# Transformer block: latent attention, bidirectional linear recurrence, gated merge, feed-forward network

A Trainium2 kernel in Tile, and a series of changes to it. Each change is traced through the code, then its result is given.

The kernel normalises 1024 tokens and 256 context rows, then computes latent projections, a recurrence in both directions, eight-head attention, a gated merge and a feed-forward part, passing most results between the parts through DRAM tiles. Most large products split each operand into an F32R high part and a low rest, and `product` sums three matmuls per chunk in PSUM. Attention walks 32 rows (eight heads by four chunks of 256 queries). It subtracts a maximum taken over all 1280 keys, forms exponentials on Activation, and works through 480 `project` units of the recurrence output between score and value matmuls. Tile supplies the semaphores and the slots of each tag; within attention `tc.manual_schedule` keeps PE, Activation, DVE and Pool in the order of the code.

## The inputs

The reference program's inputs, by name, type and shape:

~~~text
x: float32 [1, 1024, 1024]
c: float32 [1, 1024]
ctx: float32 [1, 256, 1024]
c_ctx: float32 [1024]
w_mod: float32 [1, 1024, 6144]
b_mod: float32 [1, 6144]
norm1_g: float32 [1, 1024]
w_in: float32 [1, 1024, 5280]
b_gate: float32 [1, 2048]
q_norm_g: float32 [1, 384]
kv_norm_g: float32 [1, 256]
w_uq: float32 [1, 384, 768]
w_ukv: float32 [1, 256, 1024]
w_o_attn: float32 [1, 512, 1024]
lru_conv_w: float32 [1, 4, 1280]
lru_conv_b: float32 [1, 1280]
lru_w_a: float32 [1, 2, 10, 128, 128]
lru_b_a: float32 [1, 2, 1280]
lru_w_x: float32 [1, 2, 10, 128, 128]
lru_b_x: float32 [1, 2, 1280]
lru_lambda: float32 [1, 2, 1280]
w_o_lru: float32 [1, 1280, 1024]
w_out: float32 [1, 1024, 1024]
norm2_g: float32 [1, 1024]
w_up: float32 [1, 1024, 5632]
ffn_conv_w: float32 [1, 3, 2816]
ffn_conv_b: float32 [1, 2816]
w_down: float32 [1, 2816, 1024]
final_g: float32 [1024]
~~~

## The kernel

This version passes the check below. Parts that the changes do not touch are left out, as marked.

~~~python
from contextlib import ExitStack
import numpy as np
import concourse.bass as bass
import concourse.tile as tile
from concourse import bass_isa, mybir
from concourse.masks import make_identity
F32 = mybir.dt.float32
F32R = mybir.dt.float32r
AF = mybir.ActivationFunctionType
OP = mybir.AluOpType
PSUM = bass.MemoryType.PSUM
RED = bass_isa.ReduceOp
P = 128
D = 1024
T = 1024
C = 256
A = T + C
KT = D // P
H = 8
QK = 96
NOPE = 64
VD = 64
QL = 384
KVL = 256
W = 1280
NB = W // P
F = 2816
NF = F // P
GW = 64
EPS = 1e-6
SCALE = QK ** -0.5
SEGS = ((0, 512), (512, 512), (1024, 256))
M_KV, M_Q, M_XB, M_YB, M_GL = 0, 2, 5, 15, 25
_VECS = [
# ... lines 35 to 38 left out
_VOFF = {}
# ... lines 40 to 43 left out
NV = _n
class Block:
    def __init__(self, tc, a, out, dump=None, stop=99):
        self.tc, self.nc, self.a, self.out = tc, tc.nc, a, out
        self.dump = dump
        self.stop = stop
        self.uid = 0
    def name(self, s):
        self.uid += 1
        return f"{s}_{self.uid}"
    def split(self, src, hi, lo):
        self.nc.scalar.activation(hi, src, AF.Copy)
        self.nc.vector.tensor_tensor(lo, src, hi.bitcast(F32), op=OP.subtract)
    def fetch(self, src, n=D):
        raw = self.wp.tile([P, D], F32, tag="wraw", bufs=3, name=self.name("wraw"))
        self.nc.sync.dma_start(raw[:, :n], src)
        return raw
    def ahead(self, by=3000):
        return self.tc.high_priority(by)
    def load_w(self, src, n=D, raw=None):
        with self.ahead():
            return self._load_w(src, n, raw)
    def _load_w(self, src, n, raw):
        raw = self.fetch(src, n) if raw is None else raw
        hi = self.wp.tile([P, D], F32R, tag="whi", bufs=self.spare, name=self.name("whi"))
        lo = self.wp.tile([P, D], F32R, tag="wlo", bufs=self.spare, name=self.name("wlo"))
        self.split(raw[:, :n], hi[:, :n], lo[:, :n])
        return hi, lo
    def product(self, outs, wts, nk):
        nc = self.nc
        for k in range(nk):
            for j, (wp, rp) in enumerate(((0, 0), (0, 1), (1, 0))):
                for ps, rhs in outs:
                    nc.tensor.matmul(ps, wts(k, wp), rhs(k, rp),
                                     start=(k == 0 and j == 0), stop=(k == nk - 1 and j == 2))
    def vec(self, key, j=0):
        o, _ = _VOFF[key]
        return self.vecs[:, o + j:o + j + 1]
    def run(self):
        tc, nc, a = self.tc, self.nc, self.a
        dt = lambda s, n: tc.dram_tile(s, F32, name=n)
        self.qn_d = [dt([P, 2, T], f"qnd{j}") for j in range(4)]
        self.qr_d = [dt([P, 2, T], f"qrd{j}") for j in range(2)]
        self.k_d = [dt([P, 2, A], f"kd{j}") for j in range(4)]
        self.kr_d = dt([32, 2, A], "krd")
        self.v_d = [dt([P, 2, H, P], f"vd{b}") for b in range(A // P // 2)]
        self.lru_d = [dt([P, 2, T], f"lrud{n}") for n in range(NB)]
        self.gl_d = [dt([P, T], f"gld{n}") for n in range(16)]
        self.yb_d = [dt([P, T], f"ybd{n}") for n in range(KT)]
        self.x2_d = [dt([P, D], f"x2d{n}") for n in range(T // P)]
        self.sum_d = [dt([1, T], f"sumd{h}") for h in range(H - 1)]
        self.inv_d = [dt([1, T], f"invd{h}") for h in range(H - 1)]
        self.mod_d = [dt([1, D], f"modd{n}") for n in range(4)]
        self.ao_d = [dt([P, T], f"aod{n}") for n in range(4)]
        with ExitStack() as ctx:
            pool = lambda n, **k: tc.tile_pool(name=n, bufs=1, reuse_waits="tile", **k)
# ... lines 100 to 103 left out
            self.vecs = cp.tile([P, NV], F32, name="vecs")
            nc.sync.dma_start(self.vecs, a["vecs"])
            self.ident = cp.tile([P, P], F32, name="ident")
            make_identity(nc, self.ident)
            self.ones = cp.tile([P, 1], F32, name="ones")
            nc.vector.memset(self.ones, 1.0)
            self.eps = cp.tile([P, 1], F32, name="eps")
            nc.vector.memset(self.eps, EPS)
            with pool("h", side="right") as hp:
                self.big = lambda n, dt=F32R: hp.tile([P, T], dt, tag="big", bufs=2 * NB, name=n)
# ... lines 114 to 142 left out
    def hrhs(self, g):
        return lambda k, p: self.h[p][k][g]
    def start(self):
# ... lines 146 to 148 left out
        mod = cp.tile([P, 2, KT, 2], F32, name="mod1")
        amp = cp.tile([P, KT, 2], F32, name="amp1")
        cs = cp.tile([P, KT, 2], F32, name="cs")
# ... lines 152 to 155 left out
        with self.pool("st", side="right") as sp:
            wms, xs = [], []
            def mod_load(k):
                wms.append(sp.tile([P, KT, 2 * P], F32, tag="wm", bufs=4, name=f"wm{k}"))
                nc.sync.dma_start(wms[k], a["wmod1"][k])
            def row_load(t):
                xs.append(sp.tile([P, D], F32, tag="x", bufs=A // P, name=f"x{t}"))
                nc.sync.dma_start(xs[t], a["x"][t * P:(t + 1) * P, :] if t < T // P else a["ctx"][t * P - T:(t + 1) * P - T, :])
            def mod_chunk(k):
                zt = pp.tile([P, 3 * 512], F32, tag="z", bufs=2, name=f"modps{k}")
                ps, pt = zt[:2, :2 * P], zt[:, 512:516].rearrange("p (a b) -> p a b", a=2)
                for q in range(KT):
                    nc.tensor.matmul(ps, cs[:, q, :], wms[k][:, q, :], start=(q == 0), stop=(q == KT - 1))
                row = sp.tile([2, 2 * P], F32, tag="modrow", bufs=2, name=f"modrow{k}")
                nc.vector.tensor_copy(row, ps)
                for s in range(2):
                    nc.tensor.transpose(pt[:, s, :], row[:, s * P:(s + 1) * P], self.ident[:2, :2])
                nc.vector.tensor_scalar(mod[:, 0, k, :], pt[:, 0, :], self.vec("bsh1", k), None, op0=OP.add)
                nc.vector.tensor_scalar(mod[:, 1, k, :], pt[:, 1, :], self.vec("bsc1", k), 1.0, op0=OP.add, op1=OP.add)
                nc.vector.tensor_scalar(amp[:, k, :], mod[:, 1, k, :], self.vec("n1", k), None, op0=OP.mult)
            def rows(t):
                r = self.rowscale(sp, xs[t], self.stage("junk"))
                nc.vector.tensor_scalar(xs[t], xs[t], r, None, op0=OP.mult)
            def cols(g, k):
                c0, n = SEGS[g]
                j = 0 if g < 2 else 1
                ps = self.fp.tile([P, 512], F32, tag="f", bufs=2, name=f"tp{g}_{k}")
                for t in range(n // P):
                    nc.tensor.transpose(ps[:, t * P:(t + 1) * P], xs[c0 // P + t][:, k * P:(k + 1) * P], self.ident)
                self.modsplit(ps[:, :n], amp[:, k, j:j + 1], mod[:, 0, k, j:j + 1],
                              self.h[0][k][g], self.h[1][k][g], n)
# ... lines 187 to 200 left out
    def rowscale(self, pool, xt, junk):
        nc = self.nc
        ss = pool.tile([P, 1], F32, tag="ss", bufs=4, name=self.name("ss"))
        nc.scalar.activation(junk, xt, AF.Square, accum_out=ss)
        sd = pool.tile([P, 1], F32, tag="sd", bufs=4, name=self.name("sd"))
        nc.scalar.activation(sd, ss, AF.Sqrt, bias=self.eps, scale=1.0 / D)
        r = pool.tile([P, 1], F32, tag="rs", bufs=4, name=self.name("rs"))
        nc.vector.reciprocal(r, sd)
        return r
    def modsplit(self, ps, amp, sh, hi, lo, n):
        nc = self.nc
        tmp = self.stage("mtmp")
        nc.scalar.activation(tmp[:, :n], ps, AF.Identity, bias=sh, scale=amp)
        nc.vector.tensor_copy(hi, tmp[:, :n])
        nc.vector.tensor_tensor(lo, tmp[:, :n], hi.bitcast(F32), op=OP.subtract)
    def zproj(self, pp, m, nseg, raw=None):
        hi, lo = self.load_w(self.a["wz"][m], raw=raw)
        w = lambda k, p: (hi if p == 0 else lo)[:, k * P:(k + 1) * P]
        ps = pp.tile([P, 3 * 512], F32, tag="z", bufs=2, name=self.name("z"))
        outs = [(ps[:, c0:c0 + n], self.hrhs(g)) for g, (c0, n) in enumerate(SEGS[:nseg])]
        self.product(outs, w, KT)
        return ps
    def latent(self, sp, tag, j, nt, m, n, g_key, raw=None):
        nc = self.nc
        ps = self.zproj(self.pp, m + j, 3 if n == A else 2, raw)[:, :n]
        hi = sp.tile([P, n], F32R, tag=tag + "hi", bufs=nt, name=self.name(tag + "hi"))
        lo = sp.tile([P, n], F32R, tag=tag + "lo", bufs=nt, name=self.name(tag + "lo"))
        g = self.vec(g_key, j)
        nc.scalar.activation(hi, ps, AF.Copy, scale=g)
        nc.vector.scalar_tensor_tensor(lo, ps, g, hi.bitcast(F32), op0=OP.mult, op1=OP.subtract)
        s = sp.tile([P, A], F32, tag="sq", bufs=2, name=self.name("sq"))[:, :n]
        nc.scalar.activation(s, ps, AF.Square)
        return (hi, lo), s
    def norms(self, sp, sq, n, width):
        nc = self.nc
        m = n // P
        ps = self.fp.tile([P, 512], F32, tag="f", bufs=2, name=self.name("sums"))
        for j in range(m):
            nc.tensor.matmul(ps[:, j:j + 1], sq[:, j * P:(j + 1) * P], self.ones, start=True, stop=True)
        r = sp.tile([P, m], F32, name=self.name("r"))
        nc.scalar.activation(r, ps[:, :m], AF.Sqrt, bias=self.eps, scale=1.0 / width)
        nc.vector.reciprocal(r, r)
        ps = self.pp.tile([P, 3 * 512], F32, tag="z", bufs=2, name=self.name("norms"))
        for j in range(m):
            nc.tensor.matmul(ps[:, j * P:(j + 1) * P], r[:, j:j + 1].to_broadcast([P, P]), self.ident,
                             start=True, stop=True)
        rows = sp.tile([P, A], F32, tag="rb", bufs=1, name=self.name("rb"))[:, :n]
        nc.scalar.activation(rows, ps[:, :n], AF.Copy)
        return r, rows
    def latents(self):
        nc, a, pp = self.nc, self.a, self.pp
        half = A // 2
        with self.pool("lat") as sp:
            rings = ["stg"]
            def slot(i=[0]):
                i[0] += 1
                tag = rings[i[0] // 2 % len(rings)]
                return sp.tile([P, 2, half], F32R, tag=tag, bufs=2, name=self.name(tag))
            def store(src, dest, n, rows=P, by=None):
                for c0 in range(0, n, n // 2):
                    cut = slice(c0, c0 + n // 2)
                    x = src[:, cut]
                    if by is not None:
                        x = self.stage("nk")[:, :n // 2]
                        nc.vector.tensor_tensor(x, src[:, cut], by[:, cut], op=OP.mult)
                    st = slot()[:rows, :, :n // 2]
                    self.split(x, st[:, 0, :], st[:, 1, :])
                    nc.gpsimd.dma_start(dest[:, :, cut], st.bitcast(F32))
            kn, ks = zip(*[self.latent(sp, "k", j, 2, M_KV, A, "kvg", self.early[j]) for j in range(2)])
            nc.vector.tensor_tensor(ks[0], ks[0], ks[1], op=OP.add)
            cos = sp.tile([P, T], F32, name="cos")
            sin = sp.tile([P, T], F32, name="sin")
            nc.sync.dma_start(cos, a["cos"])
            nc.sync.dma_start(sin, a["sin"])
            rw = self.wp.tile([P, KT, 32], F32, tag="wraw", bufs=3, name="krraw")
            nc.sync.dma_start(rw, a["wkr"])
            rhl = self.wp.tile([P, KT, 96], F32R, tag="whi", bufs=self.spare, name="krw")
            nc.vector.memset(rhl[:, :, 64:96].bitcast(F32), 0.0)
            self.split(rw, rhl[:, :, 0:32], rhl[:, :, 32:64])
            ps = pp.tile([P, 3 * 512], F32, tag="z", bufs=2, name="krps")
            for k in range(KT):
                for p in range(2):
                    for g, (c0, n) in enumerate(SEGS):
                        nc.tensor.matmul(ps[:96, c0:c0 + n], rhl[:, k, :], self.hrhs(g)(k, p),
                                         start=(k == 0 and p == 0), stop=(k == KT - 1 and p == 1))
            kr = sp.tile([P, A], F32, tag="sq", bufs=2, name="kr")[:32]
            nc.scalar.activation(kr, ps[32:64, :A], AF.Copy)
            nc.vector.tensor_tensor(kr, kr, ps[0:32, :A], op=OP.add)
            self.rope(kr[:, :T], 32, cos, sin, self.stage("rot"))
            store(kr, self.kr_d, A, 32)
            kr_, kb = self.norms(sp, ks[0], A, KVL)
            uk = self.load_w(a["wuk"])
            qn, qs = [], None
            for j in range(4):
                if j < 3:
                    t, s = self.latent(sp, "q", j, 3, M_Q, T, "qg")
                    qn.append(t)
                    if qs is None:
                        qs = s
                    else:
                        nc.vector.tensor_tensor(qs, qs, s, op=OP.add)
                w = lambda k, p: uk[p][:, (2 * j + k) * P:(2 * j + k + 1) * P]
                ps = pp.tile([P, 3 * 512], F32, tag="z", bufs=2, name=self.name("z"))
                outs = [(ps[:, c0:c0 + n], lambda k, p, c0=c0, n=n: kn[k][p][:, c0:c0 + n]) for c0, n in SEGS]
                self.product(outs, w, 2)
                store(ps[:, :A], self.k_d[j], A, by=kb)
            uv = self.load_w(a["wuv"])
            for b in range(A // P // 2):
                zp = pp.tile([P, 3 * 512], F32, tag="z", bufs=2, name=self.name("vps"))
# ... lines 310 to 329 left out
            for i, j in enumerate((4, 0, 1, 5, 2, 3)):
# ... lines 331 to 333 left out
                ps = pp.tile([P, 3 * 512], F32, tag="z", bufs=2, name=self.name("z"))
# ... lines 335 to 343 left out
    def rope(self, z, n, cos, sin, sw):
        nc = self.nc
        nc.vector.stream_shuffle(sw[:n], z, [(i + 16) % 32 for i in range(32)])
        nc.vector.tensor_tensor(sw[:n], sw[:n], sin[:n], op=OP.mult)
        nc.vector.tensor_tensor(z, z, cos[:n], op=OP.mult)
        nc.vector.tensor_tensor(z, z, sw[:n], op=OP.add)
    def lru(self):
# ... lines 351 to 355 left out
        e = cp.tile([P, n2], F32, name="sp_e")
        z = cp.tile([P, n2], F32, name="sp_z")
        z2 = cp.tile([P, n2], F32, name="sp_z2")
        sp4 = cp.tile([P, n2], F32, name="sp4")
        sp8 = cp.tile([P, n2], F32, name="sp8")
# ... lines 361 to 376 left out
        with self.pool("lru") as sp:
            late = self.late_mod(sp)
            T5 = lambda tag, n, dt=F32, bufs=1: sp.tile([P, A], dt, tag=tag, bufs=bufs, name=self.name(n))
            for b in range(NB):
# ... lines 381 to 392 left out
                gy = sp.tile([P, T], F32, tag="gy", bufs=1, name=self.name("gy"))
                nc.scalar.activation(gy, ps[:, :T], AF.Gelu_apprx_tanh)
                graw = sp.tile([P, 4, P], F32, tag="graw", bufs=1, name=self.name("graw"))
                nc.sync.dma_start(graw, a["wg"][b])
                ghi = sp.tile([P, 4, P], F32R, tag="ghi", bufs=1, name=self.name("ghi"))
                glo = sp.tile([P, 4, P], F32R, tag="glo", bufs=1, name=self.name("glo"))
                self.split(graw, ghi, glo)
                st = []
                for d in range(2):
                    res = []
                    for x in range(2):
                        pg = pp.tile([P, 3 * 512], F32, tag="z", bufs=2, name=self.name("g"))
# ... lines 405 to 423 left out
                for d in range(2):
# ... lines 425 to 428 left out
                    if d == 0:
                        nc.vector.tensor_tensor_scan(s[:, cs], av[:, cs], u[:, cs], 0.0, op0=OP.mult, op1=OP.add)
                        nc.vector.tensor_tensor_scan(s[:, ls], av[:, ls], u[:, ls], s[:, A - 1:A], op0=OP.mult, op1=OP.add)
                    else:
                        nc.vector.tensor_tensor_scan(s[:, ::-1], av[:, ::-1], u[:, ::-1], 0.0, op0=OP.mult, op1=OP.add)
                    next(late, None)
                hf, hb = st[0][2], st[1][2]
                nc.vector.tensor_tensor(hf[:, :T], hf[:, :T], hb[:, :T], op=OP.add)
                nc.vector.tensor_tensor(gy, gy, hf[:, :T], op=OP.mult)
                so = sp.tile([P, 2, T], F32R, tag="lo", bufs=1, name=self.name("lruo"))
                self.split(gy, so[:, 0, :], so[:, 1, :])
                nc.gpsimd.dma_start(self.lru_d[b], so.bitcast(F32))
                self.fill(3 + (b + 1) * 9 // NB if b < NB - 1 else 16)
            for _ in late:
                pass
    def attention(self):
        tc, nc, a = self.tc, self.nc, self.a
        sp, pp = self.ap, self.app
        QC = 256
        NT = A // P
        N = H * (T // QC)
        B5 = range(NT // 2)
        neg = sp.tile([P, P], F32R, name="neg")
        nc.vector.memset(neg.bitcast(F32), -1.0 / 64)
        oacc = pp.tile([P, 2, QC], F32, name="oacc")
        kv = {}
        class Rows:
            pass
        def heads(h):
            kts, vts = [], []
            for b in B5:
                kt = sp.tile([QK, 2, 2 * P], F32R, tag="k", bufs=10, name=f"k{h}_{b}")
                cols = slice(2 * P * b, 2 * P * (b + 1))
                nc.sync.dma_start(kt[:NOPE].bitcast(F32), self.k_d[h // 2][NOPE * (h % 2):NOPE * (h % 2 + 1), :, cols])
                nc.sync.dma_start(kt[NOPE:].bitcast(F32), self.kr_d[:, :, cols])
                kts.append(kt)
            for b in B5:
                vt = sp.tile([P, 2, P], F32R, tag="v", bufs=10, name=f"v{h}_{b}")
                nc.sync.dma_start(vt.bitcast(F32), self.v_d[b][:, :, h, :])
                vts.append(vt)
            kv[h] = kts, vts
        def rows(i):
            r = Rows()
            r.i, r.h, r.c = i, i // (T // QC), i % (T // QC)
            r.e = r.h % 2
            if r.c == 0:
                heads(r.h)
            r.k, r.v = kv[r.h]
            r.q = sp.tile([QK, 2, QC], F32R, tag="q", bufs=3, name=f"q{i}")
            cols = slice(r.c * QC, (r.c + 1) * QC)
            nc.sync.dma_start(r.q[:NOPE].bitcast(F32), self.qn_d[r.h // 2][NOPE * r.e:NOPE * (r.e + 1), :, cols])
            nc.sync.dma_start(r.q[NOPE:].bitcast(F32), self.qr_d[r.h // 4][32 * (r.h % 4):32 * (r.h % 4 + 1), :, cols])
            r.mx = sp.tile([P, 2, QC], F32, tag="mx", bufs=1, name=f"mx{i}")
            r.s, r.p, r.ph, r.pl = [], [], [], []
            return r
        def score(r, b):
            s = pp.tile([P, 2, QC], F32, tag="s", bufs=5, name=f"s{r.i}_{b}")
            for j in range(2):
                for i, (kp, qp) in enumerate(((0, 0), (0, 1), (1, 0))):
                    nc.tensor.matmul(s[:, j, :], r.k[b][:, kp, j * P:(j + 1) * P], r.q[:, qp, :],
                                     start=(j == 0 and i == 0), stop=False, skip_group_check=True)
            r.s.append(s)
        def peak(r, b):
            if b == 0:
                nc.scalar.activation(r.mx, r.s[0], AF.Copy)
            else:
                nc.vector.tensor_tensor(r.mx, r.s[b], r.mx, op=OP.max)
        def peak_all(r):
            r.m = sp.tile([P, QC], F32, tag="m", bufs=2, name=f"m{r.i}")
            nc.vector.tensor_tensor(r.m, r.mx[:, 0, :], r.mx[:, 1, :], op=OP.max)
            nc.gpsimd.partition_all_reduce(r.m, r.m, P, RED.max)
        def peak_parts(r):
            r.mf = sp.tile([P, QC], F32R, tag="mf", bufs=2, name=f"mf{r.i}")
            nc.vector.tensor_copy(r.mf, r.m)
            nc.vector.tensor_tensor(r.mf[64:], r.m[64:], r.mf[64:].bitcast(F32), op=OP.subtract)
        def less_peak(r, b):
            nc.tensor.matmul(r.s[b], neg, r.mf.unsqueeze(1).to_broadcast([P, 2, QC]), start=False, stop=True,
                             skip_group_check=True)
        def weight(r, b):
            p = sp.tile([P, 2, QC], F32, tag="p", bufs=5, name=f"p{r.i}_{b}")
            nc.scalar.activation(p, r.s[b], AF.Exp, scale=SCALE)
            r.p.append(p)
        def upper(r, b):
            t = sp.tile([P, 2, QC], F32R, tag="ph", bufs=5, name=f"ph{r.i}_{b}")
            nc.scalar.activation(t, r.p[b], AF.Copy)
            r.ph.append(t)
        def lower(r, b):
            t = sp.tile([P, 2, QC], F32R, tag="pl", bufs=5, name=f"pl{r.i}_{b}")
            nc.vector.tensor_tensor(t, r.p[b], r.ph[b].bitcast(F32), op=OP.subtract)
            r.pl.append(t)
        def add_a(r):
            r.acc = sp.tile([P, 2, QC], F32, tag="acc", bufs=1, name=f"acc{r.i}")
            nc.vector.tensor_tensor(r.acc, r.p[0], r.p[1], op=OP.add)
        def add_b(r):
            r.acb = sp.tile([P, 2, QC], F32, tag="acb", bufs=1, name=f"acb{r.i}")
            nc.gpsimd.tensor_tensor(r.acb, r.p[2], r.p[3], op=OP.add)
            nc.gpsimd.tensor_tensor(r.acb, r.acb, r.p[4], op=OP.add)
        def add_all(r):
            nc.vector.tensor_tensor(r.acc, r.acc, r.acb, op=OP.add)
            r.sm = sp.tile([P, QC], F32, tag="sm", bufs=2, name=f"sm{r.i}")
            nc.vector.tensor_tensor(r.sm, r.acc[:, 0, :], r.acc[:, 1, :], op=OP.add)
            nc.gpsimd.partition_all_reduce(r.sm, r.sm, P, RED.add)
            if r.h < H - 1:
                nc.sync.dma_start(self.sum_d[r.h][:, r.c * QC:(r.c + 1) * QC], r.sm[0:1])
        def value(r, b):
            r.o = oacc[:, r.i % 2, :]
            for j in range(2):
                for i, pt in enumerate((r.ph, r.pl)):
                    nc.tensor.matmul(r.o, r.v[b][:, j, :], pt[b][:, j, :],
                                     start=(b == 0 and j == 0 and i == 0), stop=(b == NT // 2 - 1 and j == 1 and i == 1),
                                     skip_group_check=True)
        def out_a(r):
            r.own, oth = slice(64 * r.e, 64 * r.e + 64), slice(64 - 64 * r.e, 128 - 64 * r.e)
            r.ao = sp.tile([P, QC], F32, tag="ao", bufs=2, name=f"ao{r.i}")
            nc.scalar.activation(r.ao[r.own], r.o[oth], AF.Copy)
        def out_b(r):
            o = r.ao[r.own]
            nc.vector.tensor_tensor(o, r.o[r.own], o, op=OP.add)
            if r.h < H - 1:
                nc.sync.dma_start(self.ao_d[r.h // 2][r.own, r.c * QC:(r.c + 1) * QC], o)
        def divide(r):
            cols = slice(r.c * QC, (r.c + 1) * QC)
            o = r.ao[r.own]
            nc.vector.reciprocal(r.sm[r.own], r.sm[r.own])
            if r.i < N - 1:
                nc.vector.tensor_tensor(o, o, r.sm[r.own], op=OP.mult)
                nc.gpsimd.dma_start(self.ao_d[r.h // 2][r.own, cols], o)
            else:
                nc.vector.tensor_tensor(raw[r.h // 2][r.own, cols], o, r.sm[r.own], op=OP.mult)
        def invert(r):
            if r.h < H - 1 and r.c == T // QC - 1:
                spread = lambda d: d.rearrange("o (p q) -> (o p) q", p=P)
                rs = sp.tile([P, T // P], F32, tag="rs", bufs=2, name=f"rs{r.h}")
                nc.sync.dma_start(rs, spread(self.sum_d[r.h]))
                nc.vector.reciprocal(rs, rs)
                nc.sync.dma_start(spread(self.inv_d[r.h]), rs)
        raw, inv = [], []
        def outputs_load():
            for j in range(4):
                raw.append(self.big(f"raw{j}", F32))
                inv.append(self.big(f"inv{j}", F32))
            for j in range(4):
                if j < 3:
                    nc.sync.dma_start(raw[j], self.ao_d[j])
                else:
                    nc.sync.dma_start(raw[j][:VD], self.ao_d[j][:VD])
                for e in range(2 if j < 3 else 1):
                    nc.sync.dma_start(inv[j][VD * e:VD * (e + 1)], self.inv_d[2 * j + e].to_broadcast([VD, T]))
            self.at = [(self.big(f"ah{j}"), self.big(f"al{j}")) for j in range(4)]
        def outputs(j):
            n = P if j < 3 else VD
            nc.vector.tensor_tensor(raw[j][:n], raw[j][:n], inv[j][:n], op=OP.mult)
        FIRST, LAST = 1, N - 0.5
        upto = lambda x: min(max(0, int(KT * 60 * (x - FIRST) / (LAST - FIRST))), KT * 60)
        lt, raws, parts, hold = self.lt, {}, {}, {}
        def project_f(m, j):
            if m < KT:
                raws[m, j] = self.fetch(a["wol"][m][:, 5 * P * j:5 * P * (j + 1)], 5 * P)
        def project_w(m, j):
            parts[m, j] = self._load_w(None, 5 * P, raws.pop((m, j)))
            project_f(m + 1, j)
        def project(u):
            m, v, q = u // 60, u // 15 % 4, u % 15
            j, g = v // 2, (v in (1, 2)) ^ (m % 2)
            if u % 60 == 0:
                hold["gb"] = self.stage("gb")
                nc.sync.dma_start(hold["gb"], self.gl_d[KT + m])
                hold["st"] = self.stage("yb")
            if j == 0 and q == 0:
                hold[g] = self.fp.tile([P, 512], F32, tag="f", bufs=2, name=f"f{u}")
            f = hold[g]
            hi, lo = parts[m, j]
            k, (wp, rp) = q // 3, ((0, 0), (0, 1), (1, 0))[q % 3]
            nc.tensor.matmul(f, (hi, lo)[wp][:, k * P:(k + 1) * P], lt[5 * j + k][rp][:, g * 512:(g + 1) * 512],
                             start=(j == 0 and q == 0), stop=(j == 1 and q == 14))
            if q < 14:
                return
            if j == 1:
                cut = slice(g * 512, (g + 1) * 512)
                d, gb = hold["st"][:, cut], hold["gb"][:, cut]
                after.append(lambda: nc.scalar.activation(d, f, AF.Copy))
                after.append(lambda: nc.gpsimd.tensor_tensor(d, d, gb, op=OP.mult))
            if v == 3:
                st = hold["st"]
                after.append(lambda: nc.gpsimd.dma_start(self.yb_d[m], st))
            if v % 2 == 1 and m + 1 < KT:
                after.append(lambda: project_w(m + 1, j))
        after = []
        share = lambda x, y: [project(u) for u in range(upto(x), upto(y))]
        with tc.manual_schedule(engines={mybir.EngineType.PE, mybir.EngineType.Activation, mybir.EngineType.DVE,
                                         mybir.EngineType.Pool}):
            cur = rows(0)
            def recurrence(lo, hi):
                for n in range(lo, hi):
                    for p in range(2):
                        t = self.lt[n][p] = self.big(f"l{n}_{p}")
                        tc.keep_in_program_order(nc.sync.dma_start(t.bitcast(F32), self.lru_d[n][:, p, :]))
            recurrence(0, 2)
            for b in B5:
                score(cur, b)
                peak(cur, b)
            project_f(0, 0)
            project_f(0, 1)
            project_w(0, 0)
            peak_all(cur)
            project_w(0, 1)
            peak_parts(cur)
            old = None
            waiting = []
            for i in range(N):
                new = rows(i + 1) if i + 1 < N else None
                if i < 3:
                    recurrence((2, 5, 8)[i], (5, 8, NB)[i])
                for b in B5:
                    less_peak(cur, b)
                if old is not None:
                    add_all(old)
                    out_b(old)
                    waiting.append(old)
                for b in (0, 1, 2):
                    weight(cur, b)
                if new is not None:
                    score(new, 0)
                    peak(new, 0)
                for b in (3, 4):
                    weight(cur, b)
                if new is not None:
                    for b in B5[1:]:
                        score(new, b)
                        peak(new, b)
                add_b(cur)
                if new is not None:
                    peak_all(new)
                for b in B5:
                    upper(cur, b)
                    lower(cur, b)
                while after:
                    after.pop(0)()
                share(i, i + 1)
                for b in B5:
                    value(cur, b)
                if new is not None:
                    peak_parts(new)
                if i == N - 1:
                    outputs(2)
                    outputs(3)
                add_a(cur)
                out_a(cur)
                if old is not None and old.h == H - 1:
                    divide(old)
                if len(waiting) > 1:
                    invert(waiting.pop(0))
                old, cur = cur, new
                if i == N - 3:
                    outputs_load()
                if i == N - 2:
                    outputs(0)
                    outputs(1)
            while after:
                after.pop(0)()
            add_all(old)
            nc.gpsimd.dma_start(raw[3][VD:, :T - QC], self.ao_d[3][VD:, :T - QC])
            out_b(old)
            for j in range(3):
                self.split(raw[j], *self.at[j])
            divide(old)
            self.split(raw[3], *self.at[3])
    def stage(self, n):
        return self.wp.tile([P, T], F32, tag="st", bufs=2, name=self.name(n))
    def fill(self, upto):
        nc = self.nc
        for m in range(self.gl_next, upto):
            hi, lo = self.load_w(self.a["wz"][M_GL + m])
            st = self.stage("gst")
            for g in range(2):
                ps = self.fp.tile([P, 512], F32, tag="f", bufs=2, name=self.name("f"))
                self.product([(ps, self.hrhs(g))], lambda k, p: (hi if p == 0 else lo)[:, k * P:(k + 1) * P], KT)
                nc.scalar.activation(st[:, g * 512:(g + 1) * 512], ps, AF.Sigmoid,
                                     bias=self.vec("bga" if m < 8 else "bgb", m % 8))
            nc.gpsimd.dma_start(self.gl_d[m], st)
        self.gl_next = max(upto, self.gl_next)
    def late_mod(self, sp):
        nc, a, tc = self.nc, self.a, self.tc
        for v in range(4):
            acc = sp.tile([P, D], F32, tag="macc", bufs=2, name=f"macc{v}")
            for k in range(KT):
                w = sp.tile([P, D], F32, tag="mw", bufs=2, name=f"mw{v}_{k}")
# ... lines 716 to 723 left out
            bm = sp.tile([P, D], F32, tag="mw", bufs=2, name=f"bm{v}")[:1]
# ... lines 725 to 727 left out
    def merge(self):
        tc, nc, a = self.tc, self.nc, self.a
        pp = self.dpp
        m2 = lambda dt, n: self.mp.tile([P, KT, 512], dt, tag="m2", bufs=4, name=n)
        self.g1r, self.g2r = (self.mp.tile([P, D], F32, name=f"g{v}r") for v in range(2))
        with self.pool("mrg", side="right") as sp:
            ld = lambda n: sp.tile([P, D], F32, tag="ld", bufs=4, name=n)
# ... lines 735 to 739 left out
            self.late = self.mp.tile([P, 2 * KT], F32, name="mod2")
            for v in (1, 2):
                nc.gpsimd.dma_start(self.late[:, (v - 1) * KT:v * KT], self.mod_d[v].rearrange("o (k p) -> p (o k)", p=P))
            mg = [m2(F32, f"mg{g}") for g in range(2)]
            for m in range(KT):
                hi, lo = self.load_w(a["woa"][m], 4 * P, None if m else first)
                ps = pp.tile([P, T], F32, tag="z", bufs=3, name=f"ya{m}")
                outs = [(ps[:, c0:c0 + n], lambda k, p, c0=c0, n=n: at[k][p][:, c0:c0 + n]) for c0, n in SEGS[:2]]
                self.product(outs, lambda k, p: (hi if p == 0 else lo)[:, k * P:(k + 1) * P], 4)
                ga, yb = ld(f"ga{m}"), ld(f"yb{m}")
                nc.sync.dma_start(ga, self.gl_d[m])
                nc.sync.dma_start(yb, self.yb_d[m])
                nc.vector.tensor_tensor(ga, ga, ps, op=OP.mult)
                for g in range(2):
                    c = slice(g * 512, (g + 1) * 512)
                    nc.vector.tensor_tensor(mg[g][:, m, :], ga[:, c], yb[:, c], op=OP.add)
            wt = []
            for k in range(KT):
                raw = self.fetch(a["wout"][k])
                ts = (self.big(f"woh{k}"), self.big(f"wol{k}"))
                self.split(raw, *ts)
                wt.append(ts)
            o = _VOFF["n2"][0]
            amp = self.cp.tile([P, KT], F32, name="amp2")
            nc.vector.scalar_tensor_tensor(amp, self.late[:, KT:], 1.0, self.vecs[:, o:o + KT], op0=OP.add, op1=OP.mult)
            self.h2 = []
            for g in range(2):
                xs = []
                for t4 in range(4):
                    t = 4 * g + t4
                    ms = [self.wp.tile([P, KT, P], F32R, tag=("whi", "wlo")[p], bufs=self.spare, name=f"ms{p}_{t}") for p in range(2)]
                    for k0, k1 in ((0, 4), (4, 7), (7, 8)) if t == 0 else ((0, 8),):
                        self.split(mg[g][:, k0:k1, t4 * P:(t4 + 1) * P], *[m[:, k0:k1, :] for m in ms])
                    xt = ld(f"xt{t}") if g else self.big(f"xt{t}", F32)
                    nc.sync.dma_start(xt, a["x"][t * P:(t + 1) * P, :])
                    ps = pp.tile([P, D], F32, tag="z", bufs=3, name=f"yo{t}")
                    outs = [(ps[:, c0:c0 + n], lambda k, p, c0=c0, n=n: wt[k][p][:, c0:c0 + n]) for c0, n in SEGS[:2]]
                    self.product(outs, lambda k, p: ms[p][:, k, :], KT)
                    tmp = self.stage("gy")
                    nc.vector.tensor_tensor(tmp, ps, self.g1r, op=OP.mult)
                    nc.vector.tensor_tensor(xt, xt, tmp, op=OP.add)
                    nc.gpsimd.dma_start(self.x2_d[t], xt)
                    r = self.rowscale(self.wp, xt, self.stage("junk"))
                    nc.vector.tensor_scalar(xt, xt, r, None, op0=OP.mult)
                    xs.append(xt)
                hs = [m2(F32R, f"h2{p}_{g}") for p in range(2)]
                for k in range(KT):
                    ps = self.fp.tile([P, 512], F32, tag="f", bufs=2, name=f"tq{g}_{k}")
                    for t4 in range(4):
                        nc.tensor.transpose(ps[:, t4 * P:(t4 + 1) * P], xs[t4][:, k * P:(k + 1) * P], self.ident)
                    self.modsplit(ps, amp[:, k:k + 1], self.late[:, k:k + 1], hs[0][:, k, :], hs[1][:, k, :], 512)
                self.h2.append(hs)
    def ffn(self):
        tc, nc, a = self.tc, self.nc, self.a
        pp = self.dpp
        nt = T // P
        with self.pool("ffn", side="right") as sp:
            x2 = []
            for t in range(nt):
                xt = sp.tile([P, D], F32, name=f"x2_{t}")
# ... lines 800 to 804 left out
            def up(j, apart=False):
                hi, lo = self.load_w(a["wup"][j])
                ps = pp.tile([P, T], F32, tag="z", bufs=3, name=self.name("up"))
                outs = [(ps[:, c0:c0 + n], r) for c0, n, r in rhs]
                for o in [[x] for x in outs] if apart else [outs]:
                    self.product(o, lambda k, p: (hi if p == 0 else lo)[:, k * P:(k + 1) * P], KT)
                return ps
            G = 2
            for f0 in range(0, NF, G):
                acts, wds = [], []
                for f in range(f0, f0 + G):
# ... lines 816 to 824 left out
                    act = sp.tile([P, 2, T], F32R, tag="act", bufs=4, name=f"act{f}")
# ... lines 826 to 829 left out
                    wd = sp.tile([P, 2, D], F32R, tag="wd", bufs=4, name=f"wd{f}")
                    self.split(raw, wd[:, 0, :], wd[:, 1, :])
                    wds.append(wd)
                for t in range(nt):
                    for c0 in (0, 512):
                        ps = self.fp.tile([P, 512], F32, tag="f", bufs=2, name=self.name("dn"))
# ... lines 836 to 844 left out
def layout(i):
    f = np.ascontiguousarray
    def tiles(w):
        k, m = w.shape
        return f(w.reshape(k // P, P, m // P, P).transpose(2, 1, 0, 3))
    def col(v):
        return v.reshape(-1, P).T
# ... lines 852 to 878 left out
    def perdir(v):
        return v.reshape(2, NB, P).transpose(2, 1, 0).reshape(P, 2 * NB)
# ... lines 881 to 892 left out
    cid = np.tile(np.arange(GW), T // GW).astype(np.float32)
# ... lines 894 to 896 left out
    a["cos"] = f(np.tile(np.concatenate([cos, cos]), (4, 1)).astype(np.float32))
    a["sin"] = f(np.tile(np.concatenate([-sin, sin]), (4, 1)).astype(np.float32))
    return a
def kernel(**inputs):
    import concourse.bacc as bacc
    from concourse.bass_utils import run_bass_kernel_spmd
    arrays = layout({k: np.asarray(v) for k, v in inputs.items()})
    nc = bacc.Bacc("TRN2", target_bir_lowering=False, num_devices=1)
    aps = {k: nc.dram_tensor(f"in_{k}_dram", v.shape, F32, kind="ExternalInput").ap() for k, v in arrays.items()}
    out = nc.dram_tensor("out_0_dram", (T, D), F32, kind="ExternalOutput").ap()
    with tile.TileContext(nc) as tc:
        Block(tc, aps, out).run()
    r = run_bass_kernel_spmd(nc, [{f"in_{k}_dram": v for k, v in arrays.items()}], core_ids=[0])
    return r.results[0]["out_0_dram"].reshape(1, T, D)
~~~

## The check

Each version is built for the chip and then run in the instruction-level simulator with its race detector on. The run must end, and the outputs must be finite and agree with the reference within bounds. A version can fail by a data race (a PSUM bank conflict among them), a semaphore race, a deadlock, NaN or inf, wrong values, a read of memory that it has not written, or a refusal by the build. The simulator fills memory that was never written with NaN and refuses most reads of bytes that still belong to an earlier tile. Tile gives a tile its slot at its first write; tiles of one tag take their slots in the order in which the code first writes them, while other ready work may be reordered; a deadlock over slots is found when the kernel is built.

## Change 1, to the kernel above

~~~diff
--- before.py
+++ after.py
@@ -552,7 +552,7 @@
             nc.vector.reciprocal(r.sm[r.own], r.sm[r.own])
             if r.i < N - 1:
                 nc.vector.tensor_tensor(o, o, r.sm[r.own], op=OP.mult)
-                nc.gpsimd.dma_start(self.ao_d[r.h // 2][r.own, cols], o)
+                nc.sync.dma_start(self.ao_d[r.h // 2][r.own, cols], o)
             else:
                 nc.vector.tensor_tensor(raw[r.h // 2][r.own, cols], o, r.sm[r.own], op=OP.mult)
         def invert(r):
@@ -572,6 +572,7 @@
                     nc.sync.dma_start(raw[j], self.ao_d[j])
                 else:
                     nc.sync.dma_start(raw[j][:VD], self.ao_d[j][:VD])
+                    nc.sync.dma_start(raw[j][VD:, :T - QC], self.ao_d[j][VD:, :T - QC])
                 for e in range(2 if j < 3 else 1):
                     nc.sync.dma_start(inv[j][VD * e:VD * (e + 1)], self.inv_d[2 * j + e].to_broadcast([VD, T]))
             self.at = [(self.big(f"ah{j}"), self.big(f"al{j}")) for j in range(4)]
~~~

The change issues the `ao_d` store in `divide` from `nc.sync` instead of `nc.gpsimd`, and adds to `outputs_load` a load of `raw[3][VD:, :T - QC]` from `ao_d[3]`. Two things are to be checked: whether all columns of `ao_d[3][VD:, :T - QC]` have been stored when the added load reads them, and whether `raw[3][VD:]` holds the last head's divided values at the final `split`.

`divide` is the only writer of `ao_d[3][VD:]`: `out_b` stores only `if r.h < H - 1`, and head 7 is rows 28 to 31 of 32. Iteration i calls `divide(old)` for row i - 1. `outputs_load()` runs at the end of i = 29 (`i == N - 3`), when row 28 has stored columns 0:256. Rows 29 and 30 store 256:512 and 512:768 in iterations 30 and 31, so both stores follow the load in program order and Tile holds them behind it. The added load names 64 x 768 elements, and 64 x 512 of them have never been written.

The second place holds. `outputs(3)` touches only `raw[3][:VD]`. After the loop the gpsimd load rewrites columns 0:768 from the finished `ao_d[3]`, and `divide(old)` for row 31 writes 768:1024 before `self.split(raw[3], *self.at[3])`.

A chip would overwrite the early bytes unread, so only the simulator's rule is broken. The added load still reads NaN fill from `ao_d[3]`.

Verdict: it produces NaN or inf.

Result: the version produced NaN or inf.

~~~text
NonfiniteError: aod3_136 has 32768 nan elements, 66.66666666666666%
~~~

## Change 2, to the kernel above

~~~diff
--- before.py
+++ after.py
@@ -756,6 +756,7 @@
             wt = []
             for k in range(KT):
                 raw = self.fetch(a["wout"][k])
+                nc.vector.tensor_tensor(raw, raw, self.g1r, op=OP.mult)
                 ts = (self.big(f"woh{k}"), self.big(f"wol{k}"))
                 self.split(raw, *ts)
                 wt.append(ts)
@@ -768,8 +769,7 @@
                 for t4 in range(4):
                     t = 4 * g + t4
                     ms = [self.wp.tile([P, KT, P], F32R, tag=("whi", "wlo")[p], bufs=self.spare, name=f"ms{p}_{t}") for p in range(2)]
-                    for k0, k1 in ((0, 4), (4, 7), (7, 8)) if t == 0 else ((0, 8),):
-                        self.split(mg[g][:, k0:k1, t4 * P:(t4 + 1) * P], *[m[:, k0:k1, :] for m in ms])
+                    self.split(mg[g][:, :, t4 * P:(t4 + 1) * P], *ms)
                     xt = ld(f"xt{t}") if g else self.big(f"xt{t}", F32)
                     nc.sync.dma_start(xt, a["x"][t * P:(t + 1) * P, :])
                     ps = pp.tile([P, D], F32, tag="z", bufs=3, name=f"yo{t}")
~~~

The change multiplies each fetched `wout` tile by `g1r` before it is split, and splits `mg` for every row tile in one call. Two things are to be checked: whether `g1r` enters the value added to `xt` exactly once, and whether the single `split` fills both `ms` tiles with every element that the product reads.

The added line scales `raw`, the fetched [P, D] tile of `wout`, in place before `self.split(raw, *ts)`, so every `wt[k]` pair carries `g1r`. `self.product` takes `ms[p][:, k, :]` as the stationary and `wt[k][p][:, c0:c0 + n]` as the moving operand, so a column of `wt` becomes the same column of `ps`, and the factor is already in `ps`. The diff keeps `nc.vector.tensor_tensor(tmp, ps, self.g1r, op=OP.mult)`, and `tmp` is what is added to `xt`. The gate therefore enters twice, in all 8 row tiles and all 1024 columns.

For the split, `mg[g]` is [P, 8, 512] and `mg[g][:, :, t4 * P:(t4 + 1) * P]` is [P, 8, 128], the shape of each `ms` tile. One call writes the same eight k as the ranges 0:4, 4:7 and 7:8 did, so this place holds.

All values are written and ordered, but `xt` receives the branch weighted by the gate a second time, and `x2_d` and `h2` inherit the error.

Verdict: it gives wrong values.

Result: the version gave wrong values.

~~~text
output 0 (1, 1024, 1024): relative error 1.384e+00 (under 2e-2 is asked for); farthest at (0, 507, 444): 11.767459869384766 for -3.904262065887451
~~~

## Change 3, to the kernel above

This one passes the check and is taken as given; later changes start from it.

~~~diff
--- before.py
+++ after.py
@@ -471,22 +471,22 @@
             r = Rows()
             r.i, r.h, r.c = i, i // (T // QC), i % (T // QC)
             r.e = r.h % 2
-            if r.c == 0:
-                heads(r.h)
+            if i == 0 or r.c == 2 and r.h < H - 1:
+                heads(r.h + (i > 0))
             r.k, r.v = kv[r.h]
-            r.q = sp.tile([QK, 2, QC], F32R, tag="q", bufs=3, name=f"q{i}")
+            r.q = sp.tile([QK + 1, 2, QC], F32R, tag="q", bufs=3, name=f"q{i}")
             cols = slice(r.c * QC, (r.c + 1) * QC)
             nc.sync.dma_start(r.q[:NOPE].bitcast(F32), self.qn_d[r.h // 2][NOPE * r.e:NOPE * (r.e + 1), :, cols])
-            nc.sync.dma_start(r.q[NOPE:].bitcast(F32), self.qr_d[r.h // 4][32 * (r.h % 4):32 * (r.h % 4 + 1), :, cols])
+            nc.sync.dma_start(r.q[NOPE:QK].bitcast(F32), self.qr_d[r.h // 4][32 * (r.h % 4):32 * (r.h % 4 + 1), :, cols])
             r.mx = sp.tile([P, 2, QC], F32, tag="mx", bufs=1, name=f"mx{i}")
             r.s, r.p, r.ph, r.pl = [], [], [], []
             return r
         def score(r, b):
             s = pp.tile([P, 2, QC], F32, tag="s", bufs=5, name=f"s{r.i}_{b}")
             for j in range(2):
-                for i, (kp, qp) in enumerate(((0, 0), (0, 1), (1, 0))):
-                    nc.tensor.matmul(s[:, j, :], r.k[b][:, kp, j * P:(j + 1) * P], r.q[:, qp, :],
-                                     start=(j == 0 and i == 0), stop=False, skip_group_check=True)
+                for qp in range(2):
+                    nc.tensor.matmul(s[:, j, :], r.k[b][:QK, 0, j * P:(j + 1) * P], r.q[:QK, qp, :],
+                                     start=(j == 0 and qp == 0), stop=False, skip_group_check=True)
             r.s.append(s)
         def peak(r, b):
             if b == 0:
~~~

## Change 4, on top of change 3

~~~diff
--- before.py
+++ after.py
@@ -85,7 +85,7 @@
         self.qn_d = [dt([P, 2, T], f"qnd{j}") for j in range(4)]
         self.qr_d = [dt([P, 2, T], f"qrd{j}") for j in range(2)]
         self.k_d = [dt([P, 2, A], f"kd{j}") for j in range(4)]
-        self.kr_d = dt([32, 2, A], "krd")
+        self.kr_d = dt([33, 2, A], "krd")
         self.v_d = [dt([P, 2, H, P], f"vd{b}") for b in range(A // P // 2)]
         self.lru_d = [dt([P, 2, T], f"lrud{n}") for n in range(NB)]
         self.gl_d = [dt([P, T], f"gld{n}") for n in range(16)]
@@ -287,7 +287,11 @@
             nc.scalar.activation(kr, ps[32:64, :A], AF.Copy)
             nc.vector.tensor_tensor(kr, kr, ps[0:32, :A], op=OP.add)
             self.rope(kr[:, :T], 32, cos, sin, self.stage("rot"))
-            store(kr, self.kr_d, A, 32)
+            store(kr, self.kr_d[:32], A, 32)
+            st = slot()[:1]
+            nc.vector.memset(st.bitcast(F32), -1.0)
+            for c0 in (0, half):
+                nc.gpsimd.dma_start(self.kr_d[32:, :, c0:c0 + half], st.bitcast(F32))
             kr_, kb = self.norms(sp, ks[0], A, KVL)
             uk = self.load_w(a["wuk"])
             qn, qs = [], None
@@ -448,8 +452,6 @@
         NT = A // P
         N = H * (T // QC)
         B5 = range(NT // 2)
-        neg = sp.tile([P, P], F32R, name="neg")
-        nc.vector.memset(neg.bitcast(F32), -1.0 / 64)
         oacc = pp.tile([P, 2, QC], F32, name="oacc")
         kv = {}
         class Rows:
@@ -457,7 +459,7 @@
         def heads(h):
             kts, vts = [], []
             for b in B5:
-                kt = sp.tile([QK, 2, 2 * P], F32R, tag="k", bufs=10, name=f"k{h}_{b}")
+                kt = sp.tile([QK + 1, 2, 2 * P], F32R, tag="k", bufs=10, name=f"k{h}_{b}")
                 cols = slice(2 * P * b, 2 * P * (b + 1))
                 nc.sync.dma_start(kt[:NOPE].bitcast(F32), self.k_d[h // 2][NOPE * (h % 2):NOPE * (h % 2 + 1), :, cols])
                 nc.sync.dma_start(kt[NOPE:].bitcast(F32), self.kr_d[:, :, cols])
@@ -497,13 +499,12 @@
             r.m = sp.tile([P, QC], F32, tag="m", bufs=2, name=f"m{r.i}")
             nc.vector.tensor_tensor(r.m, r.mx[:, 0, :], r.mx[:, 1, :], op=OP.max)
             nc.gpsimd.partition_all_reduce(r.m, r.m, P, RED.max)
-        def peak_parts(r):
-            r.mf = sp.tile([P, QC], F32R, tag="mf", bufs=2, name=f"mf{r.i}")
-            nc.vector.tensor_copy(r.mf, r.m)
-            nc.vector.tensor_tensor(r.mf[64:], r.m[64:], r.mf[64:].bitcast(F32), op=OP.subtract)
+        def peak_row(r):
+            nc.vector.tensor_copy(r.q[QK:, 0, :], r.m[QK:QK + 1])
         def less_peak(r, b):
-            nc.tensor.matmul(r.s[b], neg, r.mf.unsqueeze(1).to_broadcast([P, 2, QC]), start=False, stop=True,
-                             skip_group_check=True)
+            for j in range(2):
+                nc.tensor.matmul(r.s[b][:, j, :], r.k[b][:, 1, j * P:(j + 1) * P], r.q[:, 0, :],
+                                 start=False, stop=(j == 1), skip_group_check=True)
         def weight(r, b):
             p = sp.tile([P, 2, QC], F32, tag="p", bufs=5, name=f"p{r.i}_{b}")
             nc.scalar.activation(p, r.s[b], AF.Exp, scale=SCALE)
@@ -590,10 +591,6 @@
         def project(u):
             m, v, q = u // 60, u // 15 % 4, u % 15
             j, g = v // 2, (v in (1, 2)) ^ (m % 2)
-            if u % 60 == 0:
-                hold["gb"] = self.stage("gb")
-                nc.sync.dma_start(hold["gb"], self.gl_d[KT + m])
-                hold["st"] = self.stage("yb")
             if j == 0 and q == 0:
                 hold[g] = self.fp.tile([P, 512], F32, tag="f", bufs=2, name=f"f{u}")
             f = hold[g]
@@ -605,15 +602,22 @@
                 return
             if j == 1:
                 cut = slice(g * 512, (g + 1) * 512)
-                d, gb = hold["st"][:, cut], hold["gb"][:, cut]
-                after.append(lambda: nc.scalar.activation(d, f, AF.Copy))
-                after.append(lambda: nc.gpsimd.tensor_tensor(d, d, gb, op=OP.mult))
-            if v == 3:
-                st = hold["st"]
-                after.append(lambda: nc.gpsimd.dma_start(self.yb_d[m], st))
+                def evacuate():
+                    if v == 2:
+                        hold["gb"], hold["st"] = self.stage("gb"), self.stage("yb")
+                        nc.sync.dma_start(hold["gb"], self.gl_d[KT + m])
+                    gb, st = hold["gb"], hold["st"]
+                    nc.scalar.activation(st[:, cut], f, AF.Copy)
+                    after.append(lambda: nc.gpsimd.tensor_tensor(st[:, cut], st[:, cut], gb[:, cut], op=OP.mult))
+                    if v == 3:
+                        after.append(lambda: nc.gpsimd.dma_start(self.yb_d[m], st))
+                clear.append(evacuate)
             if v % 2 == 1 and m + 1 < KT:
                 after.append(lambda: project_w(m + 1, j))
-        after = []
+        clear, after = [], []
+        def settle(l):
+            while l:
+                l.pop(0)()
         share = lambda x, y: [project(u) for u in range(upto(x), upto(y))]
         with tc.manual_schedule(engines={mybir.EngineType.PE, mybir.EngineType.Activation, mybir.EngineType.DVE,
                                          mybir.EngineType.Pool}):
@@ -632,7 +636,7 @@
             project_w(0, 0)
             peak_all(cur)
             project_w(0, 1)
-            peak_parts(cur)
+            peak_row(cur)
             old = None
             waiting = []
             for i in range(N):
@@ -668,7 +672,8 @@
                 for b in B5:
                     value(cur, b)
                 if new is not None:
-                    peak_parts(new)
+                    peak_row(new)
+                settle(after)
                 if i == N - 1:
                     outputs(2)
                     outputs(3)
@@ -684,8 +689,8 @@
                 if i == N - 2:
                     outputs(0)
                     outputs(1)
-            while after:
-                after.pop(0)()
+            settle(clear)
+            settle(after)
             add_all(old)
             nc.gpsimd.dma_start(raw[3][VD:, :T - QC], self.ao_d[3][VD:, :T - QC])
             out_b(old)
~~~

The change carries the peak in a 97th row of `r.q` against a row of -1 in `kr_d`, adds the low key product in `less_peak`, and queues `f` evacuations on `clear`. Two things are to be checked: whether `less_peak` reads only written rows of `r.k` and `r.q`, and whether each `f` tile is evacuated before a later one needs its slot.

Row 32 of `kr_d` gets -1.0 in both planes from two DMAs of 640 columns, all 1280. `kt[NOPE:]` loads 33 rows, so `r.k[b]` is written in 97. `peak_row` writes `r.q[QK:, 0, :]` before the next iteration's `less_peak`. That place holds.

Tag `f` has two slots. Units u = 0 and u = 15 take them; u = 44 and u = 59 finish those sums and append `evacuate` to `clear`. With `upto(4)` = 47 and `upto(5)` = 62, iteration 4 also issues u = 60, which needs an `f` slot for the next m. A slot is freed only after `nc.scalar.activation(st[:, cut], f, AF.Copy)`, and `settle(clear)` stands only after the loop of 32 iterations.

Under `tc.manual_schedule` PE stops at u = 60, ahead of the `value` matmuls of iteration 4. Activation stops at `out_a` of iteration 4, which reads `r.o` from those matmuls, and both evacuations come behind it. PE waits for Activation and Activation for PE, with two slots held and none releasable.

Verdict: it deadlocks.

Result: the version deadlocked.

~~~text
DeadlockException: Deadlock detected!
Tile k3_0_6350 (needed by I-6351, InstDMACopy from kernel.py::464) is waiting for a slot of tag 'k' of pool 'att' (bufs=10); all of that tag's slots are held by k1_0_5226, k1_1_5229, k1_2_5232, k1_3_5235, k1_4_5238, k2_0_5796, k2_1_5799, k2_2_5802, k2_3_5805, k2_4_5808.
Tile v3_0_6365 (needed by I-6366, InstDMACopy from kernel.py::469) is waiting for a slot of tag 'v' of pool 'att' (bufs=10); all of that tag's slots are held by v1_0_5241, v1_1_5243, v1_2_5245, v1_3_5247, v1_4_5249, v2_0_5811, v2_1_5813, v2_2_5815, v2_3_5817, v2_4_5819.
Tile q8_6088 (needed by I-6089, InstDMACopy from kernel.py::481) is waiting for a slot of tag 'q' of pool 'att' (bufs=3); all of that tag's slots are held by q5_5662, q6_5821, q7_5954.
[cut]
~~~

## Change 5, on top of change 3

~~~diff
--- before.py
+++ after.py
@@ -85,7 +85,7 @@
         self.qn_d = [dt([P, 2, T], f"qnd{j}") for j in range(4)]
         self.qr_d = [dt([P, 2, T], f"qrd{j}") for j in range(2)]
         self.k_d = [dt([P, 2, A], f"kd{j}") for j in range(4)]
-        self.kr_d = dt([32, 2, A], "krd")
+        self.kr_d = dt([33, 2, A], "krd")
         self.v_d = [dt([P, 2, H, P], f"vd{b}") for b in range(A // P // 2)]
         self.lru_d = [dt([P, 2, T], f"lrud{n}") for n in range(NB)]
         self.gl_d = [dt([P, T], f"gld{n}") for n in range(16)]
@@ -287,7 +287,11 @@
             nc.scalar.activation(kr, ps[32:64, :A], AF.Copy)
             nc.vector.tensor_tensor(kr, kr, ps[0:32, :A], op=OP.add)
             self.rope(kr[:, :T], 32, cos, sin, self.stage("rot"))
-            store(kr, self.kr_d, A, 32)
+            store(kr, self.kr_d[:32], A, 32)
+            st = slot()[:1]
+            nc.vector.memset(st.bitcast(F32), -1.0)
+            for c0 in (0, half):
+                nc.gpsimd.dma_start(self.kr_d[32:, :, c0:c0 + half], st.bitcast(F32))
             kr_, kb = self.norms(sp, ks[0], A, KVL)
             uk = self.load_w(a["wuk"])
             qn, qs = [], None
@@ -448,8 +452,6 @@
         NT = A // P
         N = H * (T // QC)
         B5 = range(NT // 2)
-        neg = sp.tile([P, P], F32R, name="neg")
-        nc.vector.memset(neg.bitcast(F32), -1.0 / 64)
         oacc = pp.tile([P, 2, QC], F32, name="oacc")
         kv = {}
         class Rows:
@@ -457,7 +459,7 @@
         def heads(h):
             kts, vts = [], []
             for b in B5:
-                kt = sp.tile([QK, 2, 2 * P], F32R, tag="k", bufs=10, name=f"k{h}_{b}")
+                kt = sp.tile([QK + 1, 2, 2 * P], F32R, tag="k", bufs=10, name=f"k{h}_{b}")
                 cols = slice(2 * P * b, 2 * P * (b + 1))
                 nc.sync.dma_start(kt[:NOPE].bitcast(F32), self.k_d[h // 2][NOPE * (h % 2):NOPE * (h % 2 + 1), :, cols])
                 nc.sync.dma_start(kt[NOPE:].bitcast(F32), self.kr_d[:, :, cols])
@@ -497,13 +499,12 @@
             r.m = sp.tile([P, QC], F32, tag="m", bufs=2, name=f"m{r.i}")
             nc.vector.tensor_tensor(r.m, r.mx[:, 0, :], r.mx[:, 1, :], op=OP.max)
             nc.gpsimd.partition_all_reduce(r.m, r.m, P, RED.max)
-        def peak_parts(r):
-            r.mf = sp.tile([P, QC], F32R, tag="mf", bufs=2, name=f"mf{r.i}")
-            nc.vector.tensor_copy(r.mf, r.m)
-            nc.vector.tensor_tensor(r.mf[64:], r.m[64:], r.mf[64:].bitcast(F32), op=OP.subtract)
+        def peak_row(r):
+            nc.vector.tensor_copy(r.q[QK:, 0, :], r.m[QK:QK + 1])
         def less_peak(r, b):
-            nc.tensor.matmul(r.s[b], neg, r.mf.unsqueeze(1).to_broadcast([P, 2, QC]), start=False, stop=True,
-                             skip_group_check=True)
+            for j in range(2):
+                nc.tensor.matmul(r.s[b][:, j, :], r.k[b][:, 1, j * P:(j + 1) * P], r.q[:, 0, :],
+                                 start=False, stop=(j == 1), skip_group_check=True)
         def weight(r, b):
             p = sp.tile([P, 2, QC], F32, tag="p", bufs=5, name=f"p{r.i}_{b}")
             nc.scalar.activation(p, r.s[b], AF.Exp, scale=SCALE)
@@ -590,10 +591,6 @@
         def project(u):
             m, v, q = u // 60, u // 15 % 4, u % 15
             j, g = v // 2, (v in (1, 2)) ^ (m % 2)
-            if u % 60 == 0:
-                hold["gb"] = self.stage("gb")
-                nc.sync.dma_start(hold["gb"], self.gl_d[KT + m])
-                hold["st"] = self.stage("yb")
             if j == 0 and q == 0:
                 hold[g] = self.fp.tile([P, 512], F32, tag="f", bufs=2, name=f"f{u}")
             f = hold[g]
@@ -605,15 +602,22 @@
                 return
             if j == 1:
                 cut = slice(g * 512, (g + 1) * 512)
-                d, gb = hold["st"][:, cut], hold["gb"][:, cut]
-                after.append(lambda: nc.scalar.activation(d, f, AF.Copy))
-                after.append(lambda: nc.gpsimd.tensor_tensor(d, d, gb, op=OP.mult))
-            if v == 3:
-                st = hold["st"]
-                after.append(lambda: nc.gpsimd.dma_start(self.yb_d[m], st))
+                def evacuate():
+                    if v == 2:
+                        hold["gb"], hold["st"] = self.stage("gb"), self.stage("yb")
+                        nc.sync.dma_start(hold["gb"], self.gl_d[KT + m])
+                    gb, st = hold["gb"], hold["st"]
+                    nc.scalar.activation(st[:, cut], f, AF.Copy)
+                    after.append(lambda: nc.gpsimd.tensor_tensor(st[:, cut], st[:, cut], gb[:, cut], op=OP.mult))
+                    if v == 3:
+                        after.append(lambda: nc.gpsimd.dma_start(self.yb_d[m], st))
+                clear.append(evacuate)
             if v % 2 == 1 and m + 1 < KT:
                 after.append(lambda: project_w(m + 1, j))
-        after = []
+        clear, after = [], []
+        def settle(l):
+            while l:
+                l.pop(0)()
         share = lambda x, y: [project(u) for u in range(upto(x), upto(y))]
         with tc.manual_schedule(engines={mybir.EngineType.PE, mybir.EngineType.Activation, mybir.EngineType.DVE,
                                          mybir.EngineType.Pool}):
@@ -632,7 +636,7 @@
             project_w(0, 0)
             peak_all(cur)
             project_w(0, 1)
-            peak_parts(cur)
+            peak_row(cur)
             old = None
             waiting = []
             for i in range(N):
@@ -656,19 +660,19 @@
                     for b in B5[1:]:
                         score(new, b)
                         peak(new, b)
+                settle(clear)
                 add_b(cur)
                 if new is not None:
                     peak_all(new)
                 for b in B5:
                     upper(cur, b)
                     lower(cur, b)
-                while after:
-                    after.pop(0)()
                 share(i, i + 1)
                 for b in B5:
                     value(cur, b)
                 if new is not None:
-                    peak_parts(new)
+                    peak_row(new)
+                settle(after)
                 if i == N - 1:
                     outputs(2)
                     outputs(3)
@@ -684,8 +688,8 @@
                 if i == N - 2:
                     outputs(0)
                     outputs(1)
-            while after:
-                after.pop(0)()
+            settle(clear)
+            settle(after)
             add_all(old)
             nc.gpsimd.dma_start(raw[3][VD:, :T - QC], self.ao_d[3][VD:, :T - QC])
             out_b(old)
~~~

The change subtracts the peak through an extra row of `r.q` and `kr_d`, adds the low key product in `less_peak`, and moves `f` evacuations to `clear` and the settling of `after`. Two things are to be checked: whether each `f` tile is evacuated before `project` needs its slot again, and whether row `QK` of both operands is written before `less_peak` reads it.

`evacuate` is appended to `clear` at q = 14 of v = 2 and v = 3, which are units 60m + 44 and 60m + 59. With two `f` slots, the tile begun at unit 60m + 60 needs the first sum's slot and the one begun at 60m + 75 needs the second's, each 16 units later. `upto` advances by 480 / 30.5 = 15.7, so one `share` holds at most 16 consecutive units and never both ends of that distance. `settle(clear)` stands before `share` in the next iteration, so each copy is issued ahead of the matmul that needs its slot. Unit 479 is drained after the loop. `project_w(m + 1, j)` is queued 31 units before `parts[m + 1, j]` is first used, so settling `after` behind `value` still comes in time.

Row 32 of `kr_d` is stored as -1.0 over 2 x 640 columns, and `kt[NOPE:]` loads it as row 96. `peak_row` writes row 96 of plane 0 of `r.q`, before the loop for row 0 and after `value` for `new`; `less_peak` comes in the following iteration and Tile makes it wait. `score` reads `[:QK]`, so the unwritten plane 1 of row 96 has no reader. A rounded peak is common to all keys of a query and cancels against the sum of `p`.

Verdict: it passes the check.

Result: the version passed the check.
